# A change to a kernel

A Trainium2 kernel in Tile. Each change is traced through the code before it is run; then its result is given, and at the end why.

## The inputs

From the reference program:

~~~python
D_MODEL = 1024
BATCH = 1
SEQ = 1024
DEPTH = 1
DEC_BATCH = 8
DEC_SEQ = 16
PAST_LEN = 1024
CHUNK = 64
M_HEADS = 4
M_HEAD_DIM = 128
M_WIDTH = M_HEADS * M_HEAD_DIM
CONV_WIDTH = 4
A_HEADS = 8
A_HEAD_DIM = 64
A_WIDTH = A_HEADS * A_HEAD_DIM
BAND_CHUNKS = 8
WINDOW = BAND_CHUNKS * CHUNK
REL_CLIP = 128
N_REL = 2 * REL_CLIP + 1
EPS = 1e-6
IN_WIDTHS = (M_WIDTH, M_WIDTH, M_WIDTH, M_WIDTH, M_WIDTH, M_HEADS, M_HEADS,
             A_WIDTH, A_WIDTH, A_WIDTH, A_WIDTH, D_MODEL, D_MODEL)
D_IN = sum(IN_WIDTHS)
F_GATE_OFFSET = sum(IN_WIDTHS[:6])
kernel_name = "hybrid_mlstm_chunkband_stream_step"
_first_inputs = setup_inputs
_narrow_inputs = setup_inputs
~~~

The reference program's inputs, by name, type and shape:

~~~text
x_prompt: float32 [1, 1024, 1024]
x_sample: float32 [8, 16, 1024]
state_mlstm_C: float32 [1, 8, 4, 128, 128]
state_mlstm_n: float32 [1, 8, 4, 128]
state_mlstm_m: float32 [1, 8, 4]
state_mlstm_conv: float32 [1, 8, 3, 1024]
cache_attn_k: float32 [1, 8, 512, 8, 64]
cache_attn_v: float32 [1, 8, 512, 8, 64]
norm_g: float32 [1, 1024]
w_in: float32 [1, 1024, 6664]
b_in: float32 [1, 6664]
conv_w: float32 [1, 4, 1024]
conv_b: float32 [1, 1024]
m_head_g: float32 [1, 4, 128]
q_norm_g: float32 [1, 64]
k_norm_g: float32 [1, 64]
rel_bias: float32 [1, 8, 257]
w_bm: float32 [1, 512, 1024]
w_ba: float32 [1, 512, 1024]
w_out: float32 [1, 1024, 1024]
~~~

## The kernel

This version passes the check below. Parts that the changes do not touch are left out, as marked.

~~~python
from contextlib import ExitStack
import concourse.bass as bass
import concourse.tile as tile
from concourse import mybir
F32 = mybir.dt.float32
F32R = mybir.dt.float32r
I32 = mybir.dt.int32
AF = mybir.ActivationFunctionType
ALU = mybir.AluOpType
AX = mybir.AxisListType
PSUM = bass.MemoryType.PSUM
P = 128
NT = 9
NPT = 8
T = NT * P
TP = NPT * P
KD = 8
CH = 384
NCH = 3
NB = 8
TS = 16
EPS = 1e-6
BIG = 1e30
KSC = float(P ** -0.5)
HF = T // 2
HC = HF // 2
KH = KD // 2
def emit(tc, a, o, ctx):
    nc = tc.nc
    pe, dve, act, pool, sp = nc.tensor, nc.vector, nc.scalar, nc.gpsimd, nc.sync
    mm = pe.matmul
    def open_pool(name, bufs=1, side=None, space=None):
        es = ExitStack()
        kw = {"name": name, "bufs": bufs, "reuse_waits": "tile"}
        if side:
            kw["side"] = side
        if space is not None:
            kw["space"] = space
        return es, es.enter_context(tc.tile_pool(**kw))
    def keep(*args, **kw):
        es, p = open_pool(*args, **kw)
        ctx.enter_context(es)
        return p
    def rowb(ap, n):
        return bass.AP(tensor=ap.tensor, offset=ap.offset, ap=[[0, P], [1, n]])
    def f(ap):
        return ap.bitcast(F32)
    cp = keep("const", side="left")
    hp = keep("hT", side="left")
    dram = ctx.enter_context(tc.tile_pool(name="scratch", bufs=1, space=bass.MemoryType.DRAM))
    o_sc = dram.tile([4, P, T], F32, name="o_sc")
    g_sc = dram.tile([4, P, T], F32, name="g_sc")
    u_sc = dram.tile([8, P, T], F32, name="u_sc")
    qk_sc = dram.tile([8, P, T], F32, name="qk_sc")
# ... lines 55 to 57 left out
    tg_sc = dram.tile([16, P, T], F32, name="tg_sc")
    M_sc = dram.tile([36, P], F32, name="M_sc")
    dec_sc = dram.tile([64], F32, name="dec_sc")
    h_sc = dram.tile([2, P, KH, HF], F32, name="h_sc")
# ... lines 62 to 64 left out
    eps = cp.tile([P, 1], F32, name="eps")
    dve.memset(eps, EPS)
    ident = cp.tile([P, P], F32, name="ident")
    bn = cp.tile([P, 44], F32, name="bn")
    bh = cp.tile([P, 44], F32, name="bh")
    gqk = cp.tile([P, 2], F32, name="gqk")
    TOK = cp.tile([P, 4, 36], F32, name="TOK")
    DEC = cp.tile([P, 64], F32, name="DEC")
    G = cp.tile([P, 2, 36], F32, name="G")
    def consts():
        sp.dma_start(ident, a["ident"])
        sp.dma_start(bn, a["bn"])
        sp.dma_start(gqk, a["gqk"])
        dve.tensor_scalar(out=bh, in0=bn, scalar1=0.5, scalar2=None, op0=ALU.mult)
        dve.tensor_scalar(out=gqk[:, 0:1], in0=gqk[:, 0:1], scalar1=0.125, scalar2=None, op0=ALU.mult)
    def newton(y, v, t):
        dve.tensor_tensor(out=t, in0=y, in1=y, op=ALU.mult)
        dve.scalar_tensor_tensor(out=t, in0=t, scalar=-0.5, in1=v, op0=ALU.mult, op1=ALU.mult)
        dve.scalar_tensor_tensor(out=y, in0=t, scalar=1.5, in1=y, op0=ALU.add, op1=ALU.mult)
    def rsqrt(y, v, t):
        dve.tensor_scalar(out=y.bitcast(I32), in0=v.bitcast(I32), scalar1=-0.5, scalar2=1597463007.0, op0=ALU.mult, op1=ALU.add)
        for _ in range(3):
            newton(y, v, t)
    h1 = [hp.tile([P, KH, HF], F32R, name=f"h1_{q}") for q in ("hi", "lo")]
    h2 = [hp.tile([P, KH, T], F32R, name=f"h2_{q}") for q in ("hi", "lo")]
    def hcols(k, c0, c1):
        if not isinstance(k, slice) and k >= KH:
            return [t_[:, k - KH, c0:c1] for t_ in h2]
        if c1 <= HF:
            return [t_[:, k, c0:c1] for t_ in h1]
        assert c0 >= HF
        return [t_[:, k, c0 - HF:c1 - HF] for t_ in h21]
    def split(hi, lo, raw, eng=dve):
        act.activation(out=hi, in_=raw, func=AF.Copy)
        eng.tensor_tensor(out=lo, in0=raw, in1=f(hi), op=ALU.subtract)
    def mm3(ps, lhs, rhs, first, last):
        mm(ps, lhs[0], rhs[0], start=first, stop=False)
        mm(ps, lhs[0], rhs[1], start=False, stop=False)
        mm(ps, lhs[1], rhs[0], start=False, stop=last)
    def h_rhs(k, c):
        return hcols(k, c * HC, (c + 1) * HC)
    def hs(k, i):
# ... lines 107 to 117 stand in the diff
    gr = x0.tile([1, 1024], F32, tag="xt", name="gr", bufs=3)
    sp.dma_start(gr, a["norm_g"])
    gb = px0.tile([P, 1024], F32, name="gb", bufs=1)
    for _ in range(4):
# ... lines 122 to 127 stand in the diff
        if i == 0:
            consts()
        sq = x0.tile([P, 1024], F32, name="sq", bufs=1)
        st = x0.tile([P, 4], F32, name="st", bufs=3)
        ss, v, r, tt = (st[:, q:q + 1] for q in range(4))
        act.activation(out=sq, in_=xt, func=AF.Square, accum_out=ss)
        dve.tensor_scalar(out=v, in0=ss, scalar1=1.0 / 1024, scalar2=EPS, op0=ALU.mult, op1=ALU.add)
        act.activation(out=r, in_=v, func=AF.Ln)
        act.activation(out=r, in_=r, func=AF.Exp, scale=-0.5)
# ... lines 137 to 143 stand in the diff
            px = px0.tile([P, 512], F32, name="px", bufs=4)
# ... lines 145 to 151 stand in the diff
                split(mid[0], mid[1], px)
                for r_ in range(2):
                    pool.tensor_copy(out=h1[r_][:, :, c0:c0 + n1], in_=mid[r_][:, :, 0:n1])
# ... lines 155 to 197 stand in the diff
        if u == 0:
            dve.tensor_tensor(out=G[:, :, 4 * i:4 * i + 4], in0=ps[:, 256:264].rearrange("p (s h) -> p s h", s=2),
                              in1=bv[:, 256:264].rearrange("p (s h) -> p s h", s=2), op=ALU.add)
        elif u >= 2 and i >= 4:
            vd, r0 = (o["vp"], (i - 4) * P) if i < NPT else (o["vs"], 0)
            sp.dma_start(vd[r0:r0 + P, (u - 2) * 256:(u - 1) * 256], vt.rearrange("p h d -> p (h d)"))
    wts = None
    for i in range(NT):
        prenorm(i)
# ... lines 207 to 419 stand in the diff
        pe.transpose(pg[0:36, P:2 * P], G[:, 1, :], ident)
        IF = gscr(36, 2, P)
        dve.tensor_copy(out=IF.rearrange("p s t -> p (s t)"), in_=pg[0:36, 0:2 * P])
        I, Fg = IF[:, 0, :], IF[:, 1, :]
        rs = gscr(36, 2, P)
        sp.dma_start(rs, a["resets"])
# ... lines 426 to 432 stand in the diff
        dve.scalar_tensor_tensor(out=t1, in0=Fg, scalar=0.0, in1=t1, op0=ALU.min, op1=ALU.subtract)
        dve.tensor_tensor_scan(out=bb, data0=rs[:, 0, :], data1=t1, initial=0.0, op0=ALU.mult, op1=ALU.add)
        dve.tensor_tensor(out=aa, in0=I, in1=bb, op=ALU.subtract)
        dve.tensor_tensor_scan(out=A, data0=rs[:, 1, :], data1=aa, initial=0.0, op0=ALU.add, op1=ALU.max)
        pg = pp.tile([P, 512], F32, tag="mK", name="pg")
        pe.transpose(pg[0:1, 0:36], bb[:, P - 1:P], ident[0:36, 0:36])
        pe.transpose(pg[0:1, 64:100], A[:, P - 1:P], ident[0:36, 0:36])
        ba = gscr(1, 2, 32)
        dve.tensor_copy(out=ba, in_=pg[0:1, 0:128].rearrange("p (s x) -> p s x", s=2)[:, :, 0:32])
        mr = gscr(1, 4, 32)
# ... lines 443 to 451 left out
        dve.tensor_tensor(out=mr[:, 3, :], in0=mr[:, 1, :], in1=mr[:, 2, :], op=ALU.subtract)
        act.activation(out=mr[:, 3, :], in_=mr[:, 3, :], func=AF.Exp)
# ... lines 454 to 456 left out
        ml = gscr(36, 2)
        dve.tensor_copy(out=ml[0:32, :], in_=pg[0:32, 128:130])
        sl = slice(32, 36)
        v3 = lambda t_: t_[sl, :].rearrange("p (b t) -> p b t", b=NB)
        msl = gscr(36, 3, NB)
# ... lines 462 to 464 left out
        dve.tensor_tensor(out=msl[sl, 2, :], in0=m0[sl, :], in1=msl[sl, 0, :], op=ALU.subtract)
        act.activation(out=msl[sl, 2, :], in_=msl[sl, 2, :], func=AF.Exp)
        sp.dma_start(dec_sc[32:64].rearrange("(h b) -> h b", h=4), msl[sl, 2, :])
        sp.dma_start(DEC, rowb(dec_sc, 64))
        pr = slice(0, 32)
# ... lines 470 to 472 left out
        dve.tensor_scalar(out=ws[pr, :], in0=A[pr, :], scalar1=ml[pr, 0:1], scalar2=-1.0, op0=ALU.subtract, op1=ALU.mult)
        dve.tensor_tensor(out=v3(ws), in0=m0b, in1=v3(A), op=ALU.subtract)
        dve.tensor_scalar(out=we[pr, :], in0=aa[pr, :], scalar1=ml[pr, 1:2], scalar2=None, op0=ALU.subtract)
        dve.tensor_tensor(out=v3(we), in0=v3(aa), in1=msl[sl, 0, :].unsqueeze(2).to_broadcast([4, NB, TS]), op=ALU.subtract)
        dve.tensor_tensor(out=bd, in0=bb, in1=A, op=ALU.add)
        act.activation(out=ws, in_=ws, func=AF.Exp)
        act.activation(out=we, in_=we, func=AF.Exp)
        act.activation(out=bd, in_=bd, func=AF.Exp, scale=-1.0)
        sp.dma_start(M_sc, A)
        pg = pp.tile([P, 512], F32, tag="mK", name="pg")
        for q, x in enumerate((aa, ws, we, bd)):
# ... lines 484 to 489 stand in the diff
    sp.dma_start(cb, a["conv_b"])
    mg = m1.tile([P, 4], F32, name="mg", bufs=1)
    sp.dma_start(mg, a["m_head_g"])
    for t_ in (cw, cb, mg):
        pool.tensor_scalar(out=t_, in0=t_, scalar1=0.5, scalar2=1.0, op0=ALU.mult, op1=ALU.mult)
    UW = 3 + TP + NB * (TS + 3)
    def conv_part(nt, out):
        u = m1.tile([P, UW], F32, tag="u", name="u", bufs=2)
        us = u[:, 3 + TP:].rearrange("p (b x) -> p b x", b=NB)
        pool.memset(u[:, 0:3], 0.0)
        sp.dma_start(us[:, :, 0:3], a["convst"][nt])
        sp.dma_start(u[:, 3:3 + TP], u_sc[nt][:, 0:TP])
        sp.dma_start(us[:, :, 3:], u_sc[nt][:, TP:T].rearrange("p (b t) -> p b t", b=NB))
# ... lines 503 to 505 left out
        for dst, tap in ((out[:, :TP], lambda j: u[:, j:j + TP]), (cs, lambda j: us[:, :, j:j + TS])):
            act.activation(out=dst, in_=tap(0), func=AF.Identity, scale=cw[:, nt, 0:1], bias=cb[:, nt:nt + 1])
            for j in range(1, 4):
                dve.scalar_tensor_tensor(out=dst, in0=tap(j), scalar=cw[:, nt, j:j + 1], in1=dst, op0=ALU.mult, op1=ALU.add)
        sg = m1.tile([P, T], F32, tag="sg", name="sg", bufs=1)
        act.activation(out=sg, in_=out, func=AF.Tanh)
        dve.scalar_tensor_tensor(out=out, in0=sg, scalar=1.0, in1=out, op0=ALU.add, op1=ALU.mult)
    def head_inputs(h):
        qT = m1.tile([P, T], F32, tag="qT", name="qT")
        kT = m1.tile([P, T], F32, tag="kT", name="kT")
# ... lines 516 to 522 stand in the diff
    sp.dma_start(cmask, a["cmask"])
    bsel = m2.tile([P, NB], F32, name="bsel", bufs=1)
    sp.dma_start(bsel, a["bsel"])
    QPm = m2.tile([P, 4, 48], F32, name="QPm", bufs=1)
    pool.memset(QPm, 0.0)
    def mlstm_head(h, qT, kT):
        Mb = m2.tile([P, NT, P], F32, tag="Mb", name="Mb", bufs=1)
        sp.dma_start(Mb, bass.AP(tensor=M_sc.tensor, offset=M_sc[h].offset, ap=[[0, P], [4 * P, NT], [1, P]]))
# ... lines 531 to 537 left out
        def state(g):
# ... lines 539 to 541 left out
            pk = pp.tile([P, 512], F32, tag="mK", name="mK")
            kw = m2.tile([P, 3, P], F32, tag="kw", name="kw")
            for c in range(3):
                i = 3 * g + c
                pe.transpose(pk[:, c * P:(c + 1) * P], kT[:, i * P:(i + 1) * P], ident)
            for c in range(3):
                act.activation(out=kw[:, c, :], in_=pk[:, c * P:(c + 1) * P], func=AF.Copy, scale=tk(2, 3 * g + c))
            pd = pp.tile([P, 512], F32, tag="mD", name="mD")
            n = min(3, NPT - 3 * g)
            for c in range(n):
                mm(pd[:, c * 129:(c + 1) * 129], kw[:, c, :], V1[:, c, :], start=True, stop=True)
            for c in range(n):
# ... lines 554 to 556 left out
                else:
                    dve.scalar_tensor_tensor(out=C[:, i, :], in0=C[:, i - 1, :], scalar=DEC[:, 4 * i + h:4 * i + h + 1],
                                             in1=pd[:, c * 129:(c + 1) * 129], op0=ALU.mult, op1=ALU.add)
# ... lines 560 to 573 left out
        def outs(g):
# ... lines 575 to 601 left out
            for c in range(3):
                i = 3 * g + c
                s = slice(c * 129, (c + 1) * 129)
                if i == 0:
                    act.activation(out=num[:, c, :], in_=pa[:, s], func=AF.Copy)
                else:
                    act.activation(out=num[:, c, :], in_=pb[:, s], func=AF.Copy, scale=tk(1, i))
            c0 = 1 if g == 0 else 0
            n_ = num[:, c0:, :].rearrange("p c v -> p (c v)")
            dve.tensor_tensor(out=n_, in0=pa[:, c0 * 129:387], in1=n_, op=ALU.add)
            sc = m2.tile([P, 24], F32, tag="sc", name="sc")
            den, inv, ss, v, y, t = (sc[:, 3 * q:3 * q + 3] for q in range(6))
            bd = TOK[:, 3, :].rearrange("p (i h) -> p i h", h=4)[:, 3 * g:3 * g + 3, h]
            dve.tensor_tensor(out=den, in0=num[:, :, 128], in1=bd, op=ALU.max)
            dve.scalar_tensor_tensor(out=den, in0=num[:, :, 128], scalar=-1.0, in1=den, op0=ALU.mult, op1=ALU.max)
            dve.reciprocal(out=inv, in_=den)
            hh = num[:, :, 0:128]
            dve.tensor_tensor(out=hh, in0=hh, in1=inv.unsqueeze(2).to_broadcast([P, 3, P]), op=ALU.mult)
            sq = m2.tile([P, 3, P], F32, tag="msq", name="msq", bufs=1)
            pool.tensor_tensor(out=sq, in0=hh, in1=hh, op=ALU.mult)
            dve.tensor_reduce(out=ss, in_=sq, op=ALU.add, axis=AX.X)
            dve.tensor_scalar(out=v, in0=ss, scalar1=1.0 / P, scalar2=EPS, op0=ALU.mult, op1=ALU.add)
            rsqrt(y, v, t)
            pool.tensor_tensor(out=hh, in0=hh, in1=y.unsqueeze(2).to_broadcast([P, 3, P]), op=ALU.mult)
            ph = pp.tile([P, 512], F32, tag="mH", name="mH")
            for c in range(3):
                pe.transpose(ph[:, c * P:(c + 1) * P], num[:, c, 0:128], ident)
            dve.scalar_tensor_tensor(out=gt, in0=ph[:, :CH], scalar=mg[:, h:h + 1], in1=gt, op0=ALU.mult, op1=ALU.mult)
# ... lines 630 to 636 left out
        sample_state(kw)
    for h in range(4):
        nxt = head_inputs(h + 1) if h < 3 else None
        mlstm_head(h, *prev)
        prev = nxt
        for _ in range(2):
            j = gates.pop(0)
            feature_tile(load_nt(a["wn"][20 + j], eng=pool), h_rhs, g_evac(j), n=HC)
# ... lines 645 to 650 stand in the diff
    esPS, pp = open_pool("pA", bufs=1, space=PSUM)
    bm = spl.tile([P, P], F32, name="bm")
    sp.dma_start(bm, a["blockmask"])
    sel = spl.tile([P, 64], F32, name="sel")
    sp.dma_start(sel, a["sel"])
    def softmax(pS, nk, bias):
        pt = ap_.tile([P, 640], F32, tag="prob", name="prob")
        mx = ap_.tile([P, 4], F32, tag="mx", name="mx", bufs=4)
        view = pt[:, :nk]
        if len(pS.shape) == 3:
            view = view.rearrange("p (a b) -> p a b", a=pS.shape[1])
        dve.tensor_tensor_reduce(out=view, in0=pS, in1=bias, scale=1.0, scalar=-3e38, op0=ALU.add, op1=ALU.max,
                                 accum_out=mx[:, 0:1])
        dve.tensor_scalar(out=mx[:, 1:2], in0=mx[:, 0:1], scalar1=-1.0, scalar2=None, op0=ALU.mult)
        act.activation(out=pt[:, :nk], in_=pt[:, :nk], func=AF.Exp, bias=mx[:, 1:2], accum_out=mx[:, 2:3])
        dve.reciprocal(out=mx[:, 3:4], in_=mx[:, 2:3])
        pool.tensor_scalar(out=pt[:, :nk], in0=pt[:, :nk], scalar1=mx[:, 3:4], scalar2=1.0, op0=ALU.mult, op1=ALU.mult)
        return pt
    def transposed(pt, nb):
        pT = pp.tile([P, 1024], F32, tag="pT", name="pT")
# ... lines 671 to 675 left out
    def parts_of(src, half):
        raw = spl.tile([P, 512], F32, tag="raw", name="raw", bufs=3)
        for x in range(2):
            sp.dma_start(raw[64 * x:64 * x + 64, :], src[:, half * 512:half * 512 + 512])
        return raw
    def load_q(p, half):
        for j in range(2):
            raw = parts_of(qk_sc[p][64 * j:64 * j + 64], half)
            Qh[p, j, half] = bp_.tile([P, 512], F32R, tag=f"qh{j}{half}", name="q_hi", bufs=1)
            Ql[p, j, half] = bp_.tile([P, 512], F32R, tag=f"ql{j}{half}", name="q_lo", bufs=1)
            split(Qh[p, j, half], Ql[p, j, half], raw, pool)
    def load_kv(p):
        for half in range(2):
            for j in range(2):
                raw = parts_of(qk_sc[4 + p][64 * j:64 * j + 64], half)
                if not half:
                    Kst[p, j] = bp_.tile([P, TP], F32R, tag=f"K{j}", name="Kst", bufs=2)
                k_ = Kst[p, j][:, half * 512:half * 512 + 512]
# ... lines 694 to 697 left out
            vr = spl.tile([P, 512], F32, tag="raw", name="vraw", bufs=3)
# ... lines 699 to 705 left out
            BI[p, j] = bp_.tile([P, 640], F32, tag=f"bias{j}", name="bias", bufs=1)
# ... lines 707 to 733 left out
    def attend(p, i):
# ... lines 735 to 743 left out
        nk = nb * P
        probs = []
        for j in range(2):
# ... lines 747 to 749 left out
            parts = [(0, nk)] if nb < 5 else [(0, 320), (1, 320)]
# ... lines 751 to 766 left out
        for pr, t_ in probs:
# ... lines 768 to 770 left out
            src, st = transposed(pr, nb)
# ... lines 772 to 804 left out
    def sample(p):
# ... lines 806 to 816 left out
        for j in range(2):
# ... lines 818 to 822 left out
            for u in range(2):
                kr.append(spl.tile([P, 2, 512], F32, tag="kvr", name="kr", bufs=3))
# ... lines 825 to 835 left out
            for u in range(2):
                vr.append(spl.tile([P, 4, 4, 64], F32, tag="kvr", name="vr", bufs=3))
# ... lines 838 to 842 left out
            src, st = transposed(pr, 5)
# ... lines 844 to 866 left out
        px = pp.tile([P, 512], F32, tag="pv", name="px", bufs=2)
# ... lines 868 to 878 left out
    def chunk(c, w, rhs_of, evac, nk=KD):
        ps = pmain.tile([P, 512], F32, tag="pm", name="pm")
# ... lines 881 to 884 left out
    def tile_work():
        p = 0
        while p < 4 or gates:
            if p < 4 and (not p or all((p - 1, i) in done for i in range(6))):
                w = load_nt(a["wn"][16 + p], eng=pool)
                ev = silu_evac(16 + p, lambda c: za[:, c * HC:(c + 1) * HC])
# ... lines 891 to 909 left out
    def load_ops(src, k0):
        for c in range(4):
            for kk in range(0, 4, 2):
                s = slice(c * HC, (c + 1) * HC)
                raw = spl.tile([P, 1024], F32, tag="kvr", name="raw", bufs=3)[:, 0:2 * HC].rearrange("p (k t) -> p k t", k=2)
# ... lines 915 to 919 left out
    def um_evac(j):
        def ev(c, ps):
            s = slice(c * HC, (c + 1) * HC)
            t_ = stg.tile([P, HC], F32, tag="wqr", name="tm", bufs=4)
            sp.dma_start(t_, tg_sc[j][:, s])
            dve.scalar_tensor_tensor(out=t_, in0=t_, scalar=1.0, in1=ps, op0=ALU.add, op1=ALU.mult)
            act.dma_start(sm_sc[j][:, s], t_)
        return ev
    def run_line():
# ... lines 929 to 936 left out
        for _ in range(30):
            next(work["tiles"], None)
        line.now += 12000
        while True:
            while len(live) < 2 and queue:
                live.append(queue.pop(0))
            moved = False
            for th in live[:] + samples[:1]:
                n0 = line.now
                if next(th, "end") == "end":
                    if th in live:
                        live.remove(th)
# ... lines 949 to 958 left out
            if "tiles" in work:
                r = next(work["tiles"], "end")
# ... lines 961 to 966 left out
            if not did and not work and ums is not None:
                if next(ums, "end") == "end":
# ... lines 969 to 971 left out
                did = True
            if not did:
                if not live and not samples and not work and ums is None:
                    break
                line.now += 100
    run_line()
    load_ops(o_sc, 4)
    esPS.close()
# ... lines 980 to 985 stand in the diff
    x_lo = fp.tile([P, KD, T], F32R, name="x_lo", bufs=1)
    for j in range(8):
        sa = fp.tile([P, 2 * T], F32, tag="sa", name="sa")
        sm, ta = sa[:, 0:T], sa[:, T:2 * T]
        sp.dma_start(sm, sm_sc[j])
        sp.dma_start(ta, tg_sc[8 + j])
        def ev_a(c, ps):
            s = slice(c * CH, (c + 1) * CH)
            dve.scalar_tensor_tensor(out=ta[:, s], in0=ta[:, s], scalar=1.0, in1=ps, op0=ALU.add, op1=ALU.mult)
            pool.tensor_tensor(out=sm[:, s], in0=sm[:, s], in1=ta[:, s], op=ALU.add)
            split(x_hi[:, j, s], x_lo[:, j, s], sm[:, s])
        feature_tile(load_nt(a["wba"][j], 4), lambda k, c: hcols(4 + k, c * CH, (c + 1) * CH), ev_a, 4, pp, "pu")
    def x_rhs(k, c):
        s = slice(c * CH, (c + 1) * CH)
        return x_hi[:, k, s], x_lo[:, k, s]
    for e in range(8):
        def ev(c, ps):
            xr = stg.tile([P, CH], F32, tag="wqr", name="xr", bufs=4).rearrange("p (i t) -> p i t", i=3)
            sp.dma_start(xr, a["xT"][3 * c:3 * c + 3, :, e, :].rearrange("i p t -> p i t"))
            dve.scalar_tensor_tensor(out=xr, in0=ps.rearrange("p (i t) -> p i t", i=3), scalar=0.5, in1=xr, op0=ALU.mult, op1=ALU.add)
            act.dma_start(o["y"][e][:, c * CH:(c + 1) * CH], xr.rearrange("p i t -> p (i t)"))
        feature_tile(load_nt(a["wout"][e]), x_rhs, ev, KD, pp, "pu")
    esPS.close()
    esF.close()
def layout(x):
# ... lines 1011 to 1015 left out
    d["xT"] = c(xa.reshape(NT, P, KD, P).transpose(0, 3, 2, 1))
    w = x["w_in"][0].reshape(KD, P, 6664).transpose(1, 0, 2)
# ... lines 1018 to 1024 left out
    def cols(*rng):
        return c(np.concatenate([w[:, :, s:s + n] for s, n in rng], 2)), np.concatenate([b[s:s + n] for s, n in rng])
    vs = [cols((off["mv"], 256), (off["mi"], 8)), cols((off["mv"] + 256, 256)), cols((off["av"], 256)), cols((off["av"] + 256, 256))]
# ... lines 1028 to 1042 left out
    d["gqk"] = c(np.stack([np.tile(x[n][0], 2) for n in ("q_norm_g", "k_norm_g")], 1))
# ... lines 1044 to 1066 left out
    first = np.where(np.arange(36)[:, None] < 32, t[None, :] == 0, t[None, :] % TS == 0)
# ... lines 1068 to 1100 left out
~~~

## The check

Each version is built for the chip and then run in the instruction-level simulator with its race detector on. The run must end, and the outputs must be finite and agree with the reference within bounds. A version can fail by a data race, a semaphore race, a deadlock, NaN or inf, wrong values, a read of memory that it has not written, or a refusal by the build. The simulator fills memory that was never written with NaN and refuses most reads of bytes that still belong to an earlier tile. Tile gives a tile its slot at its first write; tiles of one tag take their slots in the order in which the code first writes them, while other ready work may be reordered; a deadlock over slots is found when the kernel is built. The race detector takes semaphore waits and drains, with what follows from them, as order. Queue order serves between TensorE's matmuls and transposes, except in the row-tile case below; on another engine it does not order a compute instruction's write after an earlier compute instruction's read, whatever the distance. It also counts as data races, when nothing orders them, two engines on one PSUM bank and 32-partition quadrant, reads included; two matmuls from different row tiles of one tiling mode into one bank and quadrant; and two Pool instructions in which different Q7 cores both read or both write the same 16 partitions, the cores being counted from each operand's start partition. A wait on an engine's compute instruction covers its earlier compute instructions. Most reads of SBUF or PSUM bytes last written under another tensor's name are refused, padding included.

## Change 1, to the kernel above

~~~diff
--- before.py
+++ after.py
@@ -107,11 +107,13 @@
         if k < KH and i == 4:
             return [t_[:, k, :] for t_ in mid]
         return hcols(k, i * P, (i + 1) * P)
+    esWp, wp = open_pool("wts", side="left")
+    nw = [7, 8, 8]
+    esH, hq = open_pool("h21a", side="left")
+    h21 = [hq.tile([P, KH, HF], F32R, name=f"h21_{q}") for q in ("hi", "lo")]
     esS, sp_ = open_pool("sums", side="right")
-    S_hi = [sp_.tile([P, KH, HF], F32R, name=f"S{r}_hi") for r in range(1, 5)]
-    S_lo = [sp_.tile([P, KH, HF], F32R, name=f"S{r}_lo") for r in range(1, 5)]
-    esH, hq = open_pool("h21a", side="right")
-    h21 = [hq.tile([P, KH, HF], F32R, name=f"h21_{q}") for q in ("hi", "lo")]
+    S = {r: [sp_.tile([P, KH, HF], F32R, name=f"S{r}_{q}") for q in ("hi", "lo")] for r in range(1, 4)}
+    pmain = keep("pmain", bufs=2, space=PSUM)
     es0, x0 = open_pool("x0", bufs=2, side="right")
     esp0, px0 = open_pool("px0", bufs=2, space=PSUM)
     mid = [x0.tile([P, KH, P], F32R, name=f"mid{q}", bufs=1) for q in range(2)]
@@ -122,6 +124,13 @@
         mm(gb[:, 0:P], ones, ones, start=True, stop=True)
     for q in range(2):
         mm(gb[:, q * 512:(q + 1) * 512], ones[0:1, :], gr[:, q * 512:(q + 1) * 512], start=True, stop=True)
+    def w_raw():
+        return wp.tile([P, 528], F32, tag="wr", name="wr", bufs=nw[0])
+    def w_halves(raw, n, eng=dve):
+        hi = wp.tile([P, 528], F32R, tag="wh", name="wh", bufs=nw[1])
+        lo = wp.tile([P, 528], F32R, tag="wl", name="wl", bufs=nw[2])
+        split(hi[:, :n], lo[:, :n], raw[:, :n], eng)
+        return hi, lo
     def prenorm(i):
         xt = x0.tile([P, 1024], F32, tag="xt", name="xt", bufs=3)
         sp.dma_start(xt, a["x"][i])
@@ -137,7 +146,6 @@
         newton(r, v, tt)
         c0, c1 = i * P, (i + 1) * P
         n1 = max(0, min(HF, c1) - c0)
-        pxs = []
         for q in range(2):
             x = slice(q * 512, (q + 1) * 512)
             dve.scalar_tensor_tensor(out=xt[:, x], in0=xt[:, x], scalar=r, in1=gb[:, x], op0=ALU.mult, op1=ALU.mult)
@@ -145,7 +153,6 @@
             for k in range(4):
                 pe.transpose(px[:, k * P:(k + 1) * P], xt[:, (4 * q + k) * P:(4 * q + k + 1) * P], ident)
             px = px.rearrange("p (k t) -> p k t", k=4)
-            pxs.append(px)
             if q:
                 split(h2[0][:, :, c0:c1], h2[1][:, :, c0:c1], px)
             elif 0 < n1 < P:
@@ -155,43 +162,23 @@
                     pool.tensor_copy(out=h21[r_][:, :, 0:P - n1], in_=mid[r_][:, :, n1:P])
             else:
                 split(*hcols(slice(0, KH), c0, c1), px)
-        if n1 < P:
-            n, s = P - n1, slice(c0 + n1 - HF, c1 - HF)
-            x21, x22 = (px[:, :, n1:P] for px in pxs)
-            s1, s2 = (x0.tile([P, KH, P], F32, tag="sx", name="sx", bufs=5)[:, :, 0:n] for _ in range(2))
-            act.activation(out=s1, in_=x22, func=AF.Copy)
-            dve.tensor_tensor(out=s1, in0=x21, in1=s1, op=ALU.add)
-            x11, x12 = (x0.tile([P, KH, P], F32, tag="sx", name="sx", bufs=5)[:, :, 0:n] for _ in range(2))
-            pool.tensor_tensor(out=x11, in0=f(h1[0][:, :, s]), in1=f(h1[1][:, :, s]), op=ALU.add)
-            pool.tensor_tensor(out=x12, in0=f(h2[0][:, :, s]), in1=f(h2[1][:, :, s]), op=ALU.add)
-            pool.tensor_tensor(out=s2, in0=s1, in1=x11, op=ALU.subtract)
-            split(S_hi[0][:, :, s], S_lo[0][:, :, s], s1, pool)
-            split(S_hi[1][:, :, s], S_lo[1][:, :, s], s2, pool)
-            s3 = x0.tile([P, KH, P], F32, tag="sx", name="sx", bufs=5)[:, :, 0:n]
-            dve.tensor_tensor(out=s3, in0=x11, in1=x21, op=ALU.subtract)
-            split(S_hi[2][:, :, s], S_lo[2][:, :, s], s3, pool)
-            pool.tensor_tensor(out=s2, in0=x12, in1=s2, op=ALU.subtract)
-            split(S_hi[3][:, :, s], S_lo[3][:, :, s], s2)
-    esM, pmain0 = open_pool("pmain0", bufs=2, space=PSUM)
     def value_weights(u, eng):
         n = 264 if u == 0 else 256
         w = []
-        for k in range(KD):
-            wr = x0.tile([P, 264], F32, tag="wr", name="wr", bufs=3)
-            sp.dma_start(wr[:, :n], a[f"wv{u}"][:, k, :])
-            wh = x0.tile([P, 264], F32R, tag="wh", name="wh", bufs=11)
-            wl = x0.tile([P, 264], F32R, tag="wl", name="wl", bufs=11)
-            split(wh[:, :n], wl[:, :n], wr[:, :n], eng)
-            w.append((wh[:, :n], wl[:, :n]))
-        bv = x0.tile([P, 264], F32, tag="bv", name="bv", bufs=1)
+        for k in range(0, KD, 2):
+            wr = w_raw()
+            sp.dma_start(wr[:, :2 * n].rearrange("p (k c) -> p k c", k=2), a[f"wv{u}"][:, k:k + 2, :])
+            hi, lo = w_halves(wr, 2 * n, eng)
+            w += [(hi[:, x * n:(x + 1) * n], lo[:, x * n:(x + 1) * n]) for x in range(2)]
+        bv = hq.tile([P, 264], F32, tag="bv", name="bv", bufs=1)
         sp.dma_start(bv[:, :n], rowb(a["bv"][u], n))
         return n, w, bv
     def values(u, i, wts):
         n, w, bv = wts
-        ps = pmain0.tile([P, 512], F32, tag="pm", name="pm")
+        ps = pmain.tile([P, 512], F32, tag="pm", name="pm")
         for k in range(KD):
             mm3(ps[:, :n], hs(k, i), w[k], k == 0, k == KD - 1)
-        vt = x0.tile([P, 2, P], F32, tag="vt", name="vt")
+        vt = hq.tile([P, 2, P], F32, tag="vt", name="vt", bufs=2)
         dve.tensor_tensor(out=vt.rearrange("p h d -> p (h d)"), in0=ps[:, 0:256], in1=bv[:, 0:256], op=ALU.add)
         for j in range(2):
             sp.dma_start(v_sc[2 * u + j][:, i, :], vt[:, j, :])
@@ -207,213 +194,40 @@
         if i == 0:
             wts = value_weights(0, pool)
         values(0, i, wts)
-    for u in range(1, 4):
-        wts = value_weights(u, dve)
-        for i in range(NT):
-            values(u, i, wts)
-    for q in range(2):
-        sp.dma_start(h_sc[q], f(h21[q]))
-    esM.close()
     esp0.close()
     es0.close()
-    esH.close()
-    esW, wp = open_pool("pairw", side="right")
-    esPS, pp = open_pool("pP", bufs=2, space=PSUM)
-    onesb = cp.tile([P, P], F32R, name="onesb")
-    class Ring:
-        slots = [wp.tile([P, HC], F32, tag=f"ring{k}", name="ring", bufs=1) for k in range(20)]
+    esS4, s4 = open_pool("sum4", side="right")
+    S[4] = [s4.tile([P, KH, HF], F32R, name=f"S4_{q}") for q in ("hi", "lo")]
+    esX, sx = open_pool("sumx", side="right")
+    esG, pp = open_pool("pG", space=PSUM)
+    gs_ = sx.tile([36, 1510], F32, name="gscr")
+    class Scratch:
         n = 0
-    def buf():
-        Ring.n += 1
-        return Ring.slots[(Ring.n - 1) % len(Ring.slots)]
-    ob = Ring.slots[-1][:, 0:P]
-    sp.dma_start(ob, a["onesb"])
-    act.activation(out=onesb, in_=ob, func=AF.Copy)
-    def quarter(half, kh, s):
-        c = slice(s * HC, (s + 1) * HC) if not kh else slice(half * HF + s * HC, half * HF + (s + 1) * HC)
-        return [t_[:, :, c] for t_ in (h2 if kh else h1)]
-    def sums(r, s):
-        c = slice(s * HC, (s + 1) * HC)
-        return S_hi[r - 1][:, :, c], S_lo[r - 1][:, :, c]
-    def pair_weights(n1, n2):
-        def load(n, q):
-            t_ = wp.tile([P, KH, P], F32, tag="wr", name="wr", bufs=7)
-            sp.dma_start(t_, a["wn"][n][:, KH * q:KH * q + KH, :])
-            return t_
-        def halves(x):
-            hi = wp.tile([P, KH, P], F32R, tag="wh", name="wh", bufs=8)
-            lo = wp.tile([P, KH, P], F32R, tag="wl", name="wl", bufs=8)
-            split(hi, lo, x)
-            return hi, lo
-        def sub(out, x, y):
-            pool.tensor_tensor(out=out, in0=x, in1=y, op=ALU.subtract)
-        b11, b12, b22, b21 = load(n1, 0), load(n2, 0), load(n2, 1), load(n1, 1)
-        w = {1: halves(b11)}
-        sub(b11, b12, b11)
-        w[5] = halves(b11)
-        t2 = wp.tile([P, KH, P], F32, tag="t2", name="t2", bufs=1)
-        sub(t2, b22, b11)
-        w[6] = halves(t2)
-        w[2] = halves(b21)
-        w[3] = halves(b22)
-        sub(b12, b22, b12)
-        w[7] = halves(b12)
-        sub(b21, b21, t2)
-        w[4] = halves(b21)
-        return w
-    def product(ps, w, x, first):
-        for k in range(KH):
-            for l, r in ((0, 0), (0, 1), (1, 0)):
-                mm(ps, w[l][:, k, :], x[r][:, k, :], start=first and k + l + r == 0, stop=k == KH - 1 and l == 1, skip_group_check=True)
-    def add(eng, out, x, y):
-        eng.tensor_tensor(out=out, in0=x, in1=y, op=ALU.add)
-    def chunk_of(w, s, ev):
-        X, W, Z = (pp.tile([P, 512], F32, tag=t_, name=t_)[:, :HC] for t_ in ("pX", "pW", "pZ"))
-        p1, p5, u2, t_ = buf(), buf(), buf(), buf()
-        product(X, w[1], quarter(0, 0, s), True)
-        act.activation(out=p1, in_=X, func=AF.Copy)
-        product(W, w[5], sums(1, s), True)
-        act.activation(out=p5, in_=W, func=AF.Copy)
-        pool.tensor_tensor(out=t_, in0=p1, in1=p5, op=ALU.add)
-        product(Z, w[6], sums(2, s), True)
-        add(dve, u2, Z, p1)
-        yield
-        product(X, w[2], quarter(0, 1, s), False)
-        ev(0, 0, s, X, False)
-        product(W, w[3], sums(4, s), False)
-        add(dve, u2, W, u2)
-        ev(1, 0, s, u2, True)
-        product(Z, w[7], sums(3, s), False)
-        add(dve, t_, Z, t_)
-        ev(1, 1, s, t_, True)
-        yield
-        product(Z, w[4], quarter(1, 1, s), False)
-        add(dve, p1, Z, p1)
-        ev(0, 1, s, p1, True)
-        yield
-    def cols(half, s):
-        return slice(half * HF + s * HC, half * HF + (s + 1) * HC)
-    def ev_plain(n1, n2):
-        def ev(e, half, s, x, own):
-            n = (n1, n2)[e]
-            t_ = x if own else buf()
-            act.activation(out=t_, in_=x, func=AF.Identity, bias=bn[:, n:n + 1])
-            sp.dma_start(u_sc[n][:, cols(half, s)], t_)
-        return ev
-    def ev_norm(p):
-        def ev(e, half, s, x, own):
-            n = 36 + 4 * e + p
-            z, y, t_ = (x if own else buf()), buf(), buf()
-            c, b = (wp.tile([P, HC], F32R, tag=f"sq{q}", name="sq", bufs=2) for q in range(2))
-            act.activation(out=z, in_=x, func=AF.Identity, bias=bn[:, n:n + 1])
-            act.activation(out=y, in_=z, func=AF.Square)
-            split(c, b, y, pool)
-            pn = pp.tile([P, 512], F32, tag="pN", name="pN")[:, :HC]
-            mm(pn, onesb, c, start=True, stop=False)
-            mm(pn, onesb, b, start=False, stop=True)
-            act.activation(out=y, in_=pn, func=AF.Ln, scale=1.0 / 64, bias=eps)
-            act.activation(out=y, in_=y, func=AF.Exp, scale=-0.5)
-            dve.scalar_tensor_tensor(out=t_, in0=y, scalar=-0.5 / 64, in1=y, op0=ALU.mult, op1=ALU.mult)
-            dve.scalar_tensor_tensor(out=t_, in0=pn, scalar=64 * EPS, in1=t_, op0=ALU.add, op1=ALU.mult)
-            dve.scalar_tensor_tensor(out=y, in0=t_, scalar=1.5, in1=y, op0=ALU.add, op1=ALU.mult)
-            dve.scalar_tensor_tensor(out=z, in0=z, scalar=gqk[:, e:e + 1], in1=y, op0=ALU.mult, op1=ALU.mult)
-            c_ = cols(half, s)
-            sp.dma_start(qk_sc[4 * e + p][:, c_], z)
-            if e and c_.stop > 512:
-                lo = max(c_.start, 512)
-                sp.dma_start(o["kT"][p][:, lo - 512:c_.stop - 512], z[:, lo - c_.start:])
-        return ev
-    def half_z(dst, x, n):
-        t_ = buf()
-        act.activation(out=dst, in_=x, func=AF.Identity, scale=0.5, bias=bh[:, n:n + 1])
-        act.activation(out=t_, in_=dst, func=AF.Tanh)
-        dve.scalar_tensor_tensor(out=dst, in0=t_, scalar=1.0, in1=dst, op0=ALU.add, op1=ALU.mult)
-    def ev_gate(h):
-        held = {}
-        def ev(e, half, s, x, own):
-            t_ = x if own else buf()
-            if e == 0:
-                act.activation(out=t_, in_=x, func=AF.Tanh, scale=0.5, bias=bh[:, 8 + h:9 + h])
-            else:
-                half_z(t_, x, 12 + h)
-            held[e, half, s] = t_
-            if (1 - e, half, s) in held:
-                to, tz = held[0, half, s], held[1, half, s]
-                dve.scalar_tensor_tensor(out=tz, in0=to, scalar=1.0, in1=tz, op0=ALU.add, op1=ALU.mult)
-                sp.dma_start(g_sc[h][:, cols(half, s)], tz)
-        return ev
-    jobs = [(36 + p, 40 + p, ev_norm(p)) for p in range(4)]
-    jobs += [(h, 4 + h, ev_plain(h, 4 + h)) for h in range(4)]
-    jobs += [(8 + h, 12 + h, ev_gate(h)) for h in range(4)]
-    last = None
-    for n1, n2, ev in jobs:
-        w = pair_weights(n1, n2)
-        for s in range(2):
-            ch = chunk_of(w, s, ev)
-            next(ch)
-            if last:
-                next(last)
-            next(ch)
-            last = ch
-    next(last)
-    esPS.close()
-    esW.close()
-    esS.close()
-    hq = keep("h21b", side="left")
-    h21 = [hq.tile([P, KH, HF], F32R, name=f"h21_{q}") for q in ("hi", "lo")]
-    for q in range(2):
-        sp.dma_start(f(h21[q]), h_sc[q])
-    wp = keep("ntw", side="left")
-    stg = keep("stage", bufs=2, side="left")
-    pmain = keep("pmain", bufs=2, space=PSUM)
-    def load_nt(src, nk=KD, eng=dve):
-        parts = []
-        for q in range(nk // 4):
-            wr = wp.tile([P, 4, P], F32, tag="wr", bufs=2, name="wr")
-            sp.dma_start(wr, src[:, 4 * q:4 * q + 4, :])
-            wh = wp.tile([P, 4, P], F32R, tag="wh", bufs=3, name="wh")
-            wl = wp.tile([P, 4, P], F32R, tag="wl", bufs=3, name="wl")
-            split(wh, wl, wr, eng)
-            parts.append((wh, wl))
-        return [(parts[k // 4][0][:, k % 4, :], parts[k // 4][1][:, k % 4, :]) for k in range(nk)]
-    def feature_chunk(c, w, rhs_of, evac, nk=KD, ppool=None, tag="pm", n=CH):
-        ps = (ppool or pmain).tile([P, 512], F32, tag=tag, name="pm")
-        for k in range(nk):
-            mm3(ps[:, :n], w[k], rhs_of(k, c), k == 0, k == nk - 1)
-        evac(c, ps[:, :n])
-    def feature_tile(w, rhs_of, evac, nk=KD, ppool=None, tag="pm", n=CH):
-        for c in range(T // n):
-            feature_chunk(c, w, rhs_of, evac, nk, ppool, tag, n)
-    def g_evac(j):
-        def ev(c, ps):
-            t_ = stg.tile([P, HC], F32, tag="th", name="tg")
-            act.activation(out=t_, in_=ps, func=AF.Tanh, scale=0.5, bias=bh[:, 20 + j:21 + j])
-            sp.dma_start(tg_sc[j][:, c * HC:(c + 1) * HC], t_)
-        return ev
-    def silu_evac(n, dst_of):
-        def ev(c, ps):
-            dst = dst_of(c)
-            t_ = stg.tile([P, HC], F32, tag="th", name="th")
-            act.activation(out=dst, in_=ps, func=AF.Identity, scale=0.5, bias=bh[:, n:n + 1])
-            act.activation(out=t_, in_=dst, func=AF.Tanh)
-            dve.scalar_tensor_tensor(out=dst, in0=t_, scalar=1.0, in1=dst, op0=ALU.add, op1=ALU.mult)
-        return ev
-    gates = list(range(16))
-    esPS, pp = open_pool("pM", bufs=1, space=PSUM)
-    esM1, m1 = open_pool("mlstm1", bufs=2, side="right")
-    class Scratch:
-        parts = []
     def gscr(*shape):
         n = 1
         for x in shape[1:]:
             n *= x
-        if not Scratch.parts or Scratch.parts[-1][1] + n > T:
-            tag = ("sg", "go")[len(Scratch.parts)]
-            Scratch.parts.append([m1.tile([P, T], F32, tag=tag, name="gscr", bufs=1), 0])
-        t_, k = Scratch.parts[-1]
-        Scratch.parts[-1][1] += n
-        v = t_[0:shape[0], k:k + n]
+        v = gs_[0:shape[0], Scratch.n:Scratch.n + n]
+        Scratch.n += n
         return v if len(shape) == 2 else v.rearrange("p (a b) -> p a b", a=shape[1])
+    NS = 9
+    SB = HF // NS
+    def quarter_sums(b):
+        s = slice(b * SB, (b + 1) * SB)
+        s2 = slice(HF + b * SB, HF + (b + 1) * SB)
+        t = [sx.tile([P, KH, SB], F32, tag=f"sx{q}", name="sx", bufs=1) for q in range(4)]
+        src = ((dve, h21, s), (dve, h2, s2), (pool, h1, s), (pool, h2, s))
+        for x, (eng, q, c) in zip(t, src):
+            eng.tensor_tensor(out=x, in0=f(q[0][:, :, c]), in1=f(q[1][:, :, c]), op=ALU.add)
+        x21, x22, x11, x12 = t
+        dve.tensor_tensor(out=x22, in0=x21, in1=x22, op=ALU.add)
+        split(S[1][0][:, :, s], S[1][1][:, :, s], x22)
+        dve.tensor_tensor(out=x21, in0=x11, in1=x21, op=ALU.subtract)
+        split(S[3][0][:, :, s], S[3][1][:, :, s], x21)
+        pool.tensor_tensor(out=x11, in0=x22, in1=x11, op=ALU.subtract)
+        split(S[2][0][:, :, s], S[2][1][:, :, s], x11, pool)
+        pool.tensor_tensor(out=x12, in0=x12, in1=x11, op=ALU.subtract)
+        split(S[4][0][:, :, s], S[4][1][:, :, s], x12, pool)
     def gate_rows():
         pg = pp.tile([P, 512], F32, tag="mK", name="pg")
         pe.transpose(pg[0:36, 0:P], G[:, 0, :], ident)
@@ -426,7 +240,7 @@
         m0 = gscr(36, NB)
         sp.dma_start(m0[32:36, :], a["m0"])
         t1, bb, aa, A = gscr(36, P), gscr(36, P), gscr(36, P), gscr(36, P)
-        ws, we, bd = gscr(36, P), gscr(36, P), gscr(36, P)
+        ws, we, bd = t1, gscr(36, P), gscr(36, P)
         act.activation(out=t1, in_=Fg, func=AF.Abs)
         act.activation(out=t1, in_=t1, func=AF.Exp, scale=-1.0)
         act.activation(out=t1, in_=t1, func=AF.Ln, bias=ones[0:36, 0:1])
@@ -484,6 +298,196 @@
             pe.transpose(pg[:, q * 36:(q + 1) * 36], x, ident[0:36, 0:36])
         dve.tensor_copy(out=TOK.rearrange("p q x -> p (q x)"), in_=pg[:, 0:144])
         dve.tensor_scalar(out=TOK[:, 2, :], in0=TOK[:, 2, :], scalar1=KSC, scalar2=None, op0=ALU.mult)
+    for u in range(1, 4):
+        wts = value_weights(u, dve)
+        for i in range(NT):
+            values(u, i, wts)
+            if u == 1 and i == 2:
+                gate_rows()
+            if i % 3 == 2:
+                quarter_sums(3 * (u - 1) + i // 3)
+    for q in range(2):
+        sp.dma_start(h_sc[q], f(h21[q]))
+    esG.close()
+    esX.close()
+    esH.close()
+    esR, rp = open_pool("ring", side="left")
+    esPS, pp = open_pool("pP", bufs=2, space=PSUM)
+    onesb = cp.tile([P, P], F32R, name="onesb")
+    class Ring:
+        slots = [rp.tile([P, HC], F32, tag=f"ring{k}", name="ring", bufs=1) for k in range(21)]
+        n = 0
+    def buf():
+        Ring.n += 1
+        return Ring.slots[(Ring.n - 1) % len(Ring.slots)]
+    ob = Ring.slots[-1][:, 0:P]
+    sp.dma_start(ob, a["onesb"])
+    act.activation(out=onesb, in_=ob, func=AF.Copy)
+    def quarter(half, kh, s):
+        c = slice(s * HC, (s + 1) * HC) if not kh else slice(half * HF + s * HC, half * HF + (s + 1) * HC)
+        return [t_[:, :, c] for t_ in (h2 if kh else h1)]
+    def sums(r, s):
+        c = slice(s * HC, (s + 1) * HC)
+        return [t_[:, :, c] for t_ in S[r]]
+    def pair_weights(n1, n2):
+        def load(n, q):
+            t_ = w_raw()
+            sp.dma_start(t_[:, 0:512], a["wn"][n][:, KH * q:KH * q + KH, :].rearrange("p k c -> p (k c)"))
+            return t_
+        def halves(x):
+            return [t_[:, 0:512].rearrange("p (k c) -> p k c", k=KH) for t_ in w_halves(x, 512)]
+        def sub(out, x, y):
+            pool.tensor_tensor(out=out[:, 0:512], in0=x[:, 0:512], in1=y[:, 0:512], op=ALU.subtract)
+        b11, b12, b22, b21 = load(n1, 0), load(n2, 0), load(n2, 1), load(n1, 1)
+        w = {1: halves(b11)}
+        sub(b11, b12, b11)
+        w[5] = halves(b11)
+        t2 = w_raw()
+        sub(t2, b22, b11)
+        w[6] = halves(t2)
+        w[2] = halves(b21)
+        w[3] = halves(b22)
+        sub(b12, b22, b12)
+        w[7] = halves(b12)
+        sub(b21, b21, t2)
+        w[4] = halves(b21)
+        return w
+    def product(ps, w, x, first):
+        for k in range(KH):
+            for l, r in ((0, 0), (0, 1), (1, 0)):
+                mm(ps, w[l][:, k, :], x[r][:, k, :], start=first and k + l + r == 0, stop=k == KH - 1 and l == 1, skip_group_check=True)
+    def add(eng, out, x, y):
+        eng.tensor_tensor(out=out, in0=x, in1=y, op=ALU.add)
+    def chunk_of(w, s, ev):
+        X, W, Z = (pp.tile([P, 512], F32, tag=t_, name=t_)[:, :HC] for t_ in ("pX", "pW", "pZ"))
+        p1, p5, u2, t_ = buf(), buf(), buf(), buf()
+        product(X, w[1], quarter(0, 0, s), True)
+        act.activation(out=p1, in_=X, func=AF.Copy)
+        product(W, w[5], sums(1, s), True)
+        act.activation(out=p5, in_=W, func=AF.Copy)
+        pool.tensor_tensor(out=t_, in0=p1, in1=p5, op=ALU.add)
+        product(Z, w[6], sums(2, s), True)
+        add(dve, u2, Z, p1)
+        yield
+        product(X, w[2], quarter(0, 1, s), False)
+        ev(0, 0, s, X, False)
+        product(W, w[3], sums(4, s), False)
+        add(dve, u2, W, u2)
+        ev(1, 0, s, u2, True)
+        product(Z, w[7], sums(3, s), False)
+        add(dve, t_, Z, t_)
+        ev(1, 1, s, t_, True)
+        yield
+        product(Z, w[4], quarter(1, 1, s), False)
+        add(dve, p1, Z, p1)
+        ev(0, 1, s, p1, True)
+        yield
+    def cols(half, s):
+        return slice(half * HF + s * HC, half * HF + (s + 1) * HC)
+    def ev_plain(n1, n2):
+        def ev(e, half, s, x, own):
+            n = (n1, n2)[e]
+            t_ = x if own else buf()
+            act.activation(out=t_, in_=x, func=AF.Identity, bias=bn[:, n:n + 1])
+            sp.dma_start(u_sc[n][:, cols(half, s)], t_)
+        return ev
+    def ev_norm(p):
+        def ev(e, half, s, x, own):
+            n = 36 + 4 * e + p
+            z, y = (x if own else buf()), buf()
+            c, b = (rp.tile([P, HC], F32R, tag=f"sq{q}", name="sq", bufs=3) for q in range(2))
+            act.activation(out=z, in_=x, func=AF.Identity, bias=bn[:, n:n + 1])
+            act.activation(out=y, in_=z, func=AF.Square)
+            split(c, b, y, pool)
+            pn = pmain.tile([P, 512], F32, tag="pm", name="pn")[:, :HC]
+            mm(pn, onesb, c, start=True, stop=False)
+            mm(pn, onesb, b, start=False, stop=True)
+            act.activation(out=y, in_=pn, func=AF.Ln, scale=1.0 / 64, bias=eps)
+            act.activation(out=y, in_=y, func=AF.Exp, scale=-0.5)
+            dve.scalar_tensor_tensor(out=pn, in0=pn, scalar=64 * EPS, in1=y, op0=ALU.add, op1=ALU.mult)
+            dve.scalar_tensor_tensor(out=pn, in0=pn, scalar=-0.5 / 64, in1=y, op0=ALU.mult, op1=ALU.mult)
+            dve.scalar_tensor_tensor(out=y, in0=pn, scalar=1.5, in1=y, op0=ALU.add, op1=ALU.mult)
+            dve.scalar_tensor_tensor(out=z, in0=z, scalar=gqk[:, e:e + 1], in1=y, op0=ALU.mult, op1=ALU.mult)
+            c_ = cols(half, s)
+            sp.dma_start(qk_sc[4 * e + p][:, c_], z)
+            if e and c_.stop > 512:
+                lo = max(c_.start, 512)
+                sp.dma_start(o["kT"][p][:, lo - 512:c_.stop - 512], z[:, lo - c_.start:])
+        return ev
+    def half_z(dst, x, n):
+        t_ = buf()
+        act.activation(out=dst, in_=x, func=AF.Identity, scale=0.5, bias=bh[:, n:n + 1])
+        act.activation(out=t_, in_=dst, func=AF.Tanh)
+        dve.scalar_tensor_tensor(out=dst, in0=t_, scalar=1.0, in1=dst, op0=ALU.add, op1=ALU.mult)
+    def ev_gate(h):
+        held = {}
+        def ev(e, half, s, x, own):
+            t_ = x if own else buf()
+            if e == 0:
+                act.activation(out=t_, in_=x, func=AF.Tanh, scale=0.5, bias=bh[:, 8 + h:9 + h])
+            else:
+                half_z(t_, x, 12 + h)
+            held[e, half, s] = t_
+            if (1 - e, half, s) in held:
+                to, tz = held[0, half, s], held[1, half, s]
+                dve.scalar_tensor_tensor(out=tz, in0=to, scalar=1.0, in1=tz, op0=ALU.add, op1=ALU.mult)
+                sp.dma_start(g_sc[h][:, cols(half, s)], tz)
+        return ev
+    jobs = [(h, 4 + h, ev_plain(h, 4 + h)) for h in range(4)]
+    jobs += [(36 + p, 40 + p, ev_norm(p)) for p in range(4)]
+    jobs += [(8 + h, 12 + h, ev_gate(h)) for h in range(4)]
+    last = None
+    for n1, n2, ev in jobs:
+        w = pair_weights(n1, n2)
+        for s in range(2):
+            ch = chunk_of(w, s, ev)
+            next(ch)
+            if last:
+                next(last)
+            next(ch)
+            last = ch
+    next(last)
+    esPS.close()
+    esR.close()
+    esS4.close()
+    esS.close()
+    esH, hq = open_pool("h21b", side="right")
+    h21 = [hq.tile([P, KH, HF], F32R, name=f"h21_{q}") for q in ("hi", "lo")]
+    for q in range(2):
+        sp.dma_start(f(h21[q]), h_sc[q])
+    def load_nt(src, nk=KD, eng=dve):
+        parts = []
+        for q in range(nk // 4):
+            wr = w_raw()
+            sp.dma_start(wr[:, 0:512], src[:, 4 * q:4 * q + 4, :].rearrange("p k c -> p (k c)"))
+            parts.append([t_[:, 0:512].rearrange("p (k c) -> p k c", k=4) for t_ in w_halves(wr, 512, eng)])
+        return [(parts[k // 4][0][:, k % 4, :], parts[k // 4][1][:, k % 4, :]) for k in range(nk)]
+    def feature_chunk(c, w, rhs_of, evac, nk=KD, ppool=None, tag="pm", n=CH):
+        ps = (ppool or pmain).tile([P, 512], F32, tag=tag, name="pm")
+        for k in range(nk):
+            mm3(ps[:, :n], w[k], rhs_of(k, c), k == 0, k == nk - 1)
+        evac(c, ps[:, :n])
+    def feature_tile(w, rhs_of, evac, nk=KD, ppool=None, tag="pm", n=CH):
+        for c in range(T // n):
+            feature_chunk(c, w, rhs_of, evac, nk, ppool, tag, n)
+    def g_evac(j):
+        def ev(c, ps):
+            t_ = stg.tile([P, HC], F32, tag="th", name="tg")
+            act.activation(out=t_, in_=ps, func=AF.Tanh, scale=0.5, bias=bh[:, 20 + j:21 + j])
+            sp.dma_start(tg_sc[j][:, c * HC:(c + 1) * HC], t_)
+        return ev
+    def silu_evac(n, dst_of):
+        def ev(c, ps):
+            dst = dst_of(c)
+            t_ = stg.tile([P, HC], F32, tag="th", name="th")
+            act.activation(out=dst, in_=ps, func=AF.Identity, scale=0.5, bias=bh[:, n:n + 1])
+            act.activation(out=t_, in_=dst, func=AF.Tanh)
+            dve.scalar_tensor_tensor(out=dst, in0=t_, scalar=1.0, in1=dst, op0=ALU.add, op1=ALU.mult)
+        return ev
+    gates = list(range(16))
+    esPS, pp = open_pool("pM", bufs=1, space=PSUM)
+    esM1, m1 = open_pool("mlstm1", bufs=2, side="right")
+    stg = m1
     cw = m1.tile([P, 8, 4], F32, name="cw", bufs=1)
     sp.dma_start(cw, a["conv_w"])
     cb = m1.tile([P, 8], F32, name="cb", bufs=1)
@@ -516,7 +520,6 @@
         conv_part(h, qT)
         conv_part(4 + h, kT)
         return qT, kT
-    gate_rows()
     prev = head_inputs(0)
     esM2, m2 = open_pool("mlstm2", bufs=2, side="right")
     cmask = m2.tile([P, 2, P], F32, name="cmask", bufs=1)
@@ -645,6 +648,10 @@
     esPS.close()
     esM2.close()
     esM1.close()
+    esWp.close()
+    wp = keep("ntw", side="left")
+    nw[:] = 3, 4, 4
+    stg = keep("stage", bufs=2, side="left")
     esB, bp_ = open_pool("attnP", bufs=2, side="right")
     esA, ap_ = open_pool("attn", bufs=2, side="right")
     esS, spl = open_pool("attnS", bufs=1, side="right")
@@ -980,6 +987,7 @@
     esS.close()
     esA.close()
     esB.close()
+    esH.close()
     esF, fp = open_pool("fin", bufs=2, side="right")
     esPS, pp = open_pool("pF", bufs=6, space=PSUM)
     x_hi = fp.tile([P, KD, T], F32R, name="x_hi", bufs=1)
~~~

### Trace

1. The diff, in order.
- Pools `wts` (left, `nw = 7, 8, 8`) and `h21a` (now left) come before `sums` (right, S1 to S3 only). `pmain` is kept from the start.
- `w_raw` and `w_halves` are shared 528-column weight tiles, tags `wr`, `wh`, `wl`.
- `prenorm` loses `pxs` and the sums block.
- `value_weights` loads two k per tile; `bv` and `vt` move into `hq`, and `values` uses `pmain`.
- `esp0.close()` and `es0.close()` move to just after the u = 0 loop. `sum4`, `sumx` and PSUM `pG` open after them, with `gs_` and `quarter_sums`.
- `gate_rows` reuses `t1` for `ws`. The u = 1..3 loop now also calls `gate_rows` and `quarter_sums`.
- `ring` holds 21 slots, `pn` moves to `pmain` with an in-place Newton step, and the jobs are reordered.
- `h21b` goes right, `stg = m1`, and later `wp` and `stg` are reopened. `esH.close()` comes before `fin`.

2. PSUM. In prenorm, `gb` takes 2 banks, `px` 4 and `pmain` 2, which makes 8. With `pG`, the printed `mK` takes 1 beside 2. In the product phase `pX`, `pW`, `pZ` at two each make 6, plus 2 is 8. `pF` gives 6 + 2. All fit; other lines of `pM` and `pA` are left out.

3. SBUF at u = 1..3, the tightest sum. Const: 32 + 512 + 192 + 192 + 32 + 576 + 256 + 288 = 2080, plus `onesb` 512, and `ones` 512 if it is [P, P] (its line is left out): 3104. h1 and h2: 18432 + 36864 = 55296. `wts`: 23 × 2112 = 48576. `h21a`: 18432 + 1056 + 2048 = 21536. S1 to S3: 55296. S4: 18432. `sumx`: 6048 + 4 × 1024 = 10144. The total is 212384, against 208 KiB = 212992. The Trainium skill's SBUF page gives about 208 KiB usable after the descriptor scratch, so this fits by 608 bytes on that assumption.

4. The neighbouring phases. With x0 at 4096 + 12288 + 4096 + 96 = 20576 in place of S4 and `sumx`, the sum is 204384. With the ring, 21 × 1152 + 6 × 1152 = 31104 replaces 21536 + 10144, giving 211808. Both fit. The mLSTM and attention totals cannot be formed from the printed lines.

5. Does `gs_` hold the gate scratch? Printed requests: IF 256, rs 256, m0 8, four rows 512, we and bd 256, ba 64, mr 128, ml 2, msl 24, together 1506 of 1510. Lines 443 to 464 are partly left out. `ws = t1` is written after the scan has consumed `t1`, which Tile orders. No fault is visible.

6. Are the quarter sums complete? SB = 576 / 9 = 64. b = 3(u - 1) + i // 3 gives 0, 1, 2 for u = 1 and 6, 7, 8 for u = 3, so columns 0..575 are covered. S1 = x21 + x22, S3 = x11 - x21, S2 = S1 - x11, S4 = x12 - S2, the removed formulas up to where x21 and x22 come from. Inputs h1, h2 and h21 are complete after prenorm 8. Pool operands are all SBUF. This closes.

7. Weight slots. `value_weights` writes 4 tiles each of `wh` and `wl`, so old and new make 8. `pair_weights` writes 7; the next job's seven fall on the spare slot and on those of w[1], w[5], w[6], w[2], w[3], w[7], and leave w[4], which `next(last)` still reads. Raw tiles: 5 per job in 7. No cycle.

8. Ring life in a norm chunk. p1 is position 0, stage 1 takes 0..3, stage 2 takes 4..7, the following stage 1 takes 8..11, and the last stage takes 12. Under 21, so p1 survives. For gates, t_ at 3 is held until the last stage, with positions only up to about 10 in between. This holds.

9. The new Newton step: pn = (pn + 64·EPS)·y, then pn·(-0.5/64)·y, then y = (pn + 1.5)·y, the same product as before. Each instruction has one PSUM tensor and writes fp32; the Trainium skill's PSUM page allows one PSUM tensor input on VectorE and 4-byte writes. Legal.

10. What else lived in x0 now that it closes early? The passing version kept x0 open through u = 1..3. `xt`, `sq` and `st` are used only in `prenorm`. `mid` is created by `mid = [x0.tile([P, KH, P], F32R, name=f"mid{q}", bufs=1) for q in range(2)]`. Who reads it? `hs` still says `if k < KH and i == 4: return [t_[:, k, :] for t_ in mid]`. `values` calls `hs(k, i)` for every u.

11. Does anything rebind `mid` or copy it? No printed line does. `hcols` could not serve i = 4 for k < 4: columns 512..640 straddle HF = 576, so `c1 <= HF` fails and `assert c0 >= HF` would fire. The pieces in h1 and h21 are copies, but `hs` does not use them.

12. By hand. During u = 0, i = 4, x0 is open and `mid` is valid. After i = 8, `es0.close()` gives up 20576 bytes at the right side's top. `sum4` takes 18432 of them next to S3, and `sumx` takes the remaining 2144 and more. `mid`'s 4096 bytes lie somewhere in those 20576, hence under S4, `gs_` or the `sx` tiles. At u = 1, i = 2, `gate_rows()` writes `gs_` and `quarter_sums(0)` writes the `sx` tiles and S4. At u = 1, i = 4, twelve `mm3` operands per half (k = 0..3) come from `mid`, and again at u = 2 and u = 3.

13. Could the read be kept safe by tracking? Only if the release waited for accessors traced after the close, holding S4 and `sumx` back until u = 3, i = 4. Nothing printed extends the pool, and the exit of x0 precedes these reads. A late release could instead become a refusal or a wait cycle in the build; the printed lines do not settle that. Taken as written, the matmuls read bytes whose pool has been given to other names. Correction to step 12: k = 0..3 with three matmuls each makes twelve matmuls in all, each with a `mid` operand.

14. Remaining places. `esH.close()` before `fin` is harmless for the printed reads, since `hcols(4 + k, ...)` takes h2. The left stack closes `h21a`, then ring, then `wts` in order; the right stack closes S4, then S. `stg` is looked up when an evacuation runs, so m1 and then `stage` serve in turn.

15. Weighing: space is close but adds up, and the arithmetic holds. The stale `mid` at u = 1, i = 4 does not depend on data. The forecast is a refused read of memory that has passed to another tile, with a build refusal or deadlock as lesser possibilities.

Verdict before the run: it reads memory that it has not written, or goes out of bounds (chance of passing: 10 in 100).

### Result

The version passed the check.

## Why change 1 passed

A near version was refused by the build:

~~~text
ValueError: Not enough space for pool "sumx" with 12.65625 kb per partition, max_allocated=0 in MemoryType.SB. There was 10.34375 kb per partition left
  Pool allocated at kernel.py:39
  line 1101, in kernel: build(nc, arrays)
  line 1093, in build: with ExitStack() as ctx:
~~~

From that version to this one (the hunks that bear on the fault; 5 others are left out):

~~~diff
--- before.py
+++ after.py
@@ -200,5 +201,5 @@
     esX, sx = open_pool("sumx", side="right")
     esG, pp = open_pool("pG", space=PSUM)
-    gs_ = sx.tile([36, 1700], F32, name="gscr")
+    gs_ = sx.tile([36, 1510], F32, name="gscr")
     class Scratch:
         n = 0
@@ -210,5 +211,5 @@
         Scratch.n += n
         return v if len(shape) == 2 else v.rearrange("p (a b) -> p a b", a=shape[1])
-    NS = 6
+    NS = 9
     SB = HF // NS
     def quarter_sums(b):
@@ -240,5 +241,5 @@
         sp.dma_start(m0[32:36, :], a["m0"])
         t1, bb, aa, A = gscr(36, P), gscr(36, P), gscr(36, P), gscr(36, P)
-        ws, we, bd = gscr(36, P), gscr(36, P), gscr(36, P)
+        ws, we, bd = t1, gscr(36, P), gscr(36, P)
         act.activation(out=t1, in_=Fg, func=AF.Abs)
         act.activation(out=t1, in_=t1, func=AF.Exp, scale=-1.0)
@@ -304,6 +305,6 @@
             if u == 1 and i == 2:
                 gate_rows()
-            if (i == 4 or i == 8) and u < 4:
-                quarter_sums(2 * u - 2 + (i == 8))
+            if i % 3 == 2:
+                quarter_sums(3 * (u - 1) + i // 3)
     for q in range(2):
         sp.dma_start(h_sc[q], f(h21[q]))
@@ -315,5 +316,5 @@
     onesb = cp.tile([P, P], F32R, name="onesb")
     class Ring:
-        slots = [rp.tile([P, HC], F32, tag=f"ring{k}", name="ring", bufs=1) for k in range(22)]
+        slots = [rp.tile([P, HC], F32, tag=f"ring{k}", name="ring", bufs=1) for k in range(21)]
         n = 0
     def buf():
~~~

The near version's message decides the space question: `sumx` wanted 12.65625 kb and 10.34375 kb, or 10592 bytes, was left. That request was `gs_` at 1700 columns (6816 bytes padded) plus four `sx` tiles of KH × 96 × 4 = 1536 bytes, 12960 in all. Now `gs_ = sx.tile([36, 1510], ...)` takes 6048 and `NS = 9` makes each tile 1024, so the pool takes 10144 and 448 bytes remain. The shorter scratch holds because `ws, we, bd = t1, gscr(36, P), gscr(36, P)` saves 128 columns (1506 by the printed requests), and `t1` is dead once the scan has read it. `if i % 3 == 2:` makes the nine calls that cover 576 columns.

The other risk is `mid`, read by `hs` at i = 4 for u = 1 to 3 after `es0.close()`. Likely, Tile's release rule covers it: a release depends on all accessors, and scheduling comes when the context exits. Writes of S4 and `sumx` over those bytes can then wait for the last `mid` matmul. No cycle follows, since `values` and `value_weights` read neither S nor `gs_`, and other ready work may go ahead of the waiting writes. The run shows the pass, not this schedule.

On a chip. No chip run of this version is shown, and a pass in the simulator leaves that open.

The trace in hindsight. Steps 12 and 13 went wrong. Step 12 took `es0.close()` for the moment at which `mid` loses its bytes, and read `gate_rows()` before the u = 1, i = 4 matmuls in source order as the order of execution. Step 13 raised the right question, whether the release waits for later accessors, then dropped it and named a possible wait cycle without tracing one. The printed code shows none: `values` takes `hs`, `w` and `bv`, all independent of `quarter_sums` and `gate_rows`.

Step 3 gave 608 bytes spare; the message implies 10592 - 10144 = 448, so 160 bytes were missed. It still fits. Taking the same 160 over to step 4's ring total gives 211968 of 212992, where 22 slots would exceed it by 128 (not run). Step 8 omitted the previous chunk's last `buf()`: a norm chunk's last stage takes position 13, not 12, still under 21.

To carry over. When a pool is closed before a printed later read of its tile, check whether the new occupants' writes can wait for that read without a cycle through what the reader needs, before forecasting a stale read. For a repacked pool, add padded bytes against the space the build reports.
